# A change to a kernel

A Trainium2 kernel in raw Bass. Each change is traced through the code before it is run; then its result is given, and at the end why.

## The inputs

From the reference program:

~~~python
D_MODEL = 1024
BATCH = 1
SEQ = 512
DEPTH = 1
D_MIX = D_MODEL
D_A = D_MIX // 2
D_B = D_MIX - D_A
N_HEADS_A = 8
HEAD_DIM_A = D_A // N_HEADS_A
N_GROUPS_B = 8
GROUP_DIM_B = D_B // N_GROUPS_B
CHUNK = 128
CONV_WIDTH = 31
D_IN = 2 * D_A + 2 * D_B
D_FF = -(-8 * D_MODEL // (3 * 256)) * 256
N_MOD = 6
EPS = 1e-6
DEPTH_2 = 2
HEAD_DIM = 64
FOX_HEADS = 8
NSA_HEADS = 8
NSA_KV_GROUPS = 2
NSA_GROUP_SIZE = NSA_HEADS // NSA_KV_GROUPS
CMP_BLOCK = 32
CMP_STRIDE = 16
SLC_BLOCK = 64
N_SELECT = 16
WINDOW = 512
Q_BLOCK = 128
POOL_WINDOWS = (2, 4, 8, 16)
POOL_GROUP = D_MODEL // len(POOL_WINDOWS)
FFN_HIDDEN = -(-8 * D_MODEL // (3 * 256)) * 256
RMS_EPS = 1e-6
NEG_INF = -1e30
BIG = 1e30
N_EVEN = (DEPTH_2 + 1) // 2
N_ODD = DEPTH_2 // 2
MIX_WIDTH = (FOX_HEADS + NSA_HEADS) * HEAD_DIM
KV_DIM = NSA_KV_GROUPS * HEAD_DIM
IN_COLS = sum(IN_SIZES)
_drawn_inputs = setup_inputs
def setup_inputs(seed=0):
    out = dict(first_inputs(seed))
    for name, value in second_inputs(seed + 1).items():
        if name != "x":
            out[name + "_2"] = value
    return out
def setup_inputs(seed=0):
    import zlib
    import numpy as np
    out = dict(_drawn_inputs(seed))
    spreads = {}
    factors = {'b_in': 4.644, 'a_ln_g': 4.483, 'a_ln_b': 8.0, 'b_conv_b': 4.27, 'b_gn_b': 6.684}
    for name, (base, spread) in spreads.items():
        noise = np.random.default_rng([zlib.crc32(name.encode()), seed]).standard_normal(out[name].shape)
        drawn = base * np.exp(spread * noise) if base else spread * noise
        out[name] = __import__('jax').numpy.asarray(drawn.astype(out[name].dtype))
    for name, factor in factors.items():
        out[name] = (out[name] * factor).astype(out[name].dtype)
    return out
~~~

## The kernel

This version passes the check below. Parts that the changes do not touch are left out, as marked.

~~~python
from contextlib import ExitStack
import numpy as np
import concourse.bass as bass
from concourse import mybir
F32 = mybir.dt.float32
F32R = mybir.dt.float32r
ALU = mybir.AluOpType
ACT = mybir.ActivationFunctionType
P = 128
S = 512
D = 1024
C = D // P
# ... lines 13 to 19 left out
CF = FF // P
KH = CF // 2
# ... lines 22 to 34 left out
COL = {}
_at = 0
for _n, _w in _SIZES:
    COL[_n] = _at
    _at += _w
NVEC = _at
ADA_N = 8
# ... lines 42 to 46 left out
G = {"w_out": 2, "ffi0": 11, "ffo0": 4, "att5": 2, "att6": 4, "att_out": 2, "ffi1": 11, "ffo1": 4,
     "pool": 1, "ffi2": 11, "ffo2": 4}
ROUND, N0, O0 = {}, {}, {}
LAG = 3
_r, _b, _o = R_P1 + 4, 16, 2 + 16
for _n in ("w_out", "ffi0", "ffo0", "att5", "att6", "att_out", "ffi1", "ffo1", "pool", "ffi2", "ffo2"):
    ROUND[_n], N0[_n], O0[_n] = _r, _b, _o
    _r += G[_n]
    _b += 0 if _n == "pool" else 4 * G[_n]
    _o += 8 if _n == "pool" else (2 if _n.startswith("ffo") else 4) * G[_n]
def build_program(nc, xT, vec, ada_w, w_in, w_out, ffi, ffo, ln_rows, ws, bs, att_w, att_out, bf, pe, w1, w2,
                  pool_w, f2i, f2o, outT):
    ctx = ExitStack()
    with ctx:
        def sb(name, shape, dt=F32):
            return ctx.enter_context(nc.sbuf_tensor(name, shape, dt))
        def sem(name):
            return ctx.enter_context(nc.semaphore(name))
        RAW = [sb(f"raw{i}", [P, KH * P]) for i in range(4)]
        WH = [sb(f"w_hi{i}", [P, KH * P], F32R) for i in range(2)]
        WL = [sb(f"w_lo{i}", [P, KH * P], F32R) for i in range(2)]
        X = sb("x_res", [P, C, S])
# ... lines 69 to 71 left out
        HH = sb("h_hi", [P, C, S], F32R)
        with ExitStack() as sub:
            HS = sub.enter_context(nc.sbuf_tensor("h_scratch", [P, C, S], F32))
        HL = sb("h_lo", [P, C, S], F32R)
        TMP = sb("tmp", [P, 2, S])
        TMP2 = sb("tmp2", [P, 2, S])
        VEC = sb("vec_sb", [P, NVEC])
        MOD = sb("mod", [P, 64])
        GS = sb("gs", [P, 3, C])
        PG = sb("pool_gs", [P, C])
        CACT = sb("c_act", [P, C])
        IDN = sb("ident", [P, P])
# ... lines 84 to 89 stand in the diff
        PS = [ctx.enter_context(nc.psum_tensor(f"bank{i}", [P, S], F32)) for i in range(2)]
        QB = ctx.enter_context(nc.psum_tensor("bank23", [P, 2, S], F32))
        TB = ctx.enter_context(nc.psum_tensor("bank45", [P, 2, S], F32))
# ... lines 93 to 99 stand in the diff
            U = lb("u_act", [P, CA, S])
            V = lb("v_act", [P, CA, S])
            Y = lb("y_pad", [P, CA, S + TAPS])
            SIG = lb("sig", [P, S])
            CV = lb("conv", [P, CA, S])
# ... lines 105 to 115 left out
            AAC = lb("ada_acc", [P, 2, D])
# ... lines 117 to 119 left out
            AWB = lb("ada_w", [P, 4, D])
            R8 = SIG[0:GB, :]
        with ExitStack() as life:
            def lb2(name, shape, dt=F32):
                return life.enter_context(nc.sbuf_tensor(name, shape, dt))
            with ExitStack() as sub:
                W1B = sub.enter_context(nc.sbuf_tensor("w1b", [P, 2, CMPB, P], F32))
            AH = lb2("ao_hi", [P, C, S], F32R)
            AL = lb2("ao_lo", [P, C, S], F32R)
# ... lines 129 to 162 left out
        with ExitStack() as life:
            def lb3(name, shape, dt=F32):
                return life.enter_context(nc.sbuf_tensor(name, shape, dt))
            FH = lb3("hid_hi", [P, CF, S], F32R)
            FL = lb3("hid_lo", [P, CF, S], F32R)
            M = lb3("m_out", [P, C, S])
            RQ = M[:, 0, :]
            SXM, SMM = HS[:, 6, :], HS[:, 7, :]
            TXM, TMM = HS[:, 2:4, :], HS[:, 4:6, :]
            LW, LACC = (M[:, 4 * i:4 * i + 4, :].rearrange("p (r a) s -> p r (a s)", r=2) for i in range(2))
        with ExitStack() as life:
            ZT = life.enter_context(nc.sbuf_tensor("pool_z_tok", [P, TC, D], F32))
        ld = [sem(f"raw_loaded{i}") for i in range(4)]
        whi, wlo, mm = sem("w_hi_ready"), sem("w_lo_ready"), sem("block_multiplied")
        ev = [sem(f"bank{i}_evacuated") for i in range(2)]
        raw_used = sem("raw_block_used")
        ld_ada = [sem(f"ada_block_loaded{i}") for i in range(4)]
        ada_used = sem("ada_block_added")
        ld_late = [sem(f"late_ada_loaded{i}") for i in range(2)]
# ... lines 182 to 187 stand in the diff
            "const_ready", "pool_chain", "c_ready", "mod_ready"))
        store_done = sem("store_done")
        ld_small = sem("att_vectors_loaded")
        wait_held = sem("wait_held")
        x_ready = sem("x_final")
        n_ms = sem("norm_mean_square")
        n_rs = sem("norm_power")
        n_dg = sem("norm_diagonal")
        n_rb = sem("norm_broadcast")
        n_sq = sem("norm_squares")
        n_used = sem("norm_squares_summed")
        n_acc = sem("norm_running_sum")
        n_t = sem("normed_chunk")
        n_hi = sem("normed_chunk_hi")
        n_lo = sem("normed_chunk_lo")
        n_xm = sem("x_times_m")
        n_xms = sem("x_times_m_summed")
        n_mms = sem("m_squares_summed")
        n_st = sem("next_mean_square_steps")
        rq_ready = sem("token_scale_in_sbuf")
        class Norm:
            def __init__(self, count, turn, at, n_acc_):
                self.count, self.turn = count, turn
                self.sq, self.used, self.acc, self.t, self.hi, self.lo = at
                self.acc_end = at[2] + n_acc_
        kinds = (("n1", C, 1, C - 1, C, C, C), ("nb", CA, 1, CA - 1, CA, CA, CA), ("na", CA, 1, CA - 1, CA, CA, CA),
                 ("n2", C, 1, C + 1, C, C, C), ("nf", C, 1, C + 1, C, 0, 0), ("q0", C, 1, C - 1, C, C, C),
# ... lines 215 to 217 left out
        nj, at = {}, [0] * 6
# ... lines 219 to 221 left out
        def split_hi(n, par, s, kc, rnd, first=False):
# ... lines 223 to 225 left out
            nc.scalar.activation(WH[par][:, 0:kc * P], RAW[s][:, 0:kc * P], ACT.Copy).then_inc(whi, 1)
# ... lines 227 to 237 left out
        def follow(name):
            return {"w_out": (C, ROUND["ffi0"]), "ffi0": (KH, ROUND["ffo0"]), "ffo0": (C, ROUND["att5"]),
                    "att5": (C, ROUND["att6"]), "att6": (C, ROUND["att_out"]), "att_out": (C, ROUND["ffi1"]),
                    "ffi1": (KH, ROUND["ffo1"]), "ffo1": None, "ffi2": (KH, ROUND["ffo2"]), "ffo2": None}[name]
        def kc_of(name):
            return KH if name.startswith("ffo") else C
        def phase_splits(name, eng, step, evac):
            kc, nxt = kc_of(name), follow(name)
            uniform = nxt is not None and nxt[0] == kc
            def body(g, last):
                for t in range(4):
                    n = N0[name] + 4 * g + t
# ... lines 250 to 253 left out
                    elif nxt is not None:
                        step(n + 2, t % 2, t - 2, nxt[0], nxt[1])
                    evac(g, t)
            groups(eng, G[name], uniform, body)
# ... lines 258 to 261 left out
        def block(n, par, kc, hi, lo, k0, bank, start, stop, ready=None, between=None):
            pe_ = nc.tensor
            pe_.wait_ge(wlo, n + 1)
            for k in range(kc):
                if ready is not None:
                    pe_.wait_ge(n_lo, ready + k + 1)
                w_h, w_l = WH[par][:, k * P:(k + 1) * P], WL[par][:, k * P:(k + 1) * P]
                pe_.matmul(bank[:, :], w_h, hi[:, k0 + k, :], start=start and k == 0, stop=False)
                pe_.matmul(bank[:, :], w_h, lo[:, k0 + k, :], start=False, stop=False)
                last = pe_.matmul(bank[:, :], w_l, hi[:, k0 + k, :], start=False, stop=stop and k == kc - 1)
                if between is not None and k < kc - 1:
                    between(k)
            last.then_inc(mm, 1)
        def pe_phase(name, hi, lo, ready):
            with nc.tensor.Fori(0, G[name]) as g:
                for t in range(4):
                    nc.tensor.wait_ge(ev[t % 2], O0[name] // 2 + 2 * g + t // 2)
                    block(N0[name] + 4 * g + t, t % 2, C, hi, lo, 0, PS[t % 2], True, True,
                          ready if t == 0 else None)
        def pe_phase_renewed(name, q):
            pe_, n = nc.tensor, N0[name]
            def part(t, k):
                w_h, w_l = WH[t][:, k * P:(k + 1) * P], WL[t][:, k * P:(k + 1) * P]
                pe_.matmul(PS[t][:, :], w_h, HH[:, k, :], start=k == 0, stop=False)
                pe_.matmul(PS[t][:, :], w_h, HL[:, k, :], start=False, stop=False)
                return pe_.matmul(PS[t][:, :], w_l, HH[:, k, :], start=False, stop=k == C - 1)
            for step in range(C + LAG):
                if step < C:
                    if step == 0:
                        pe_.wait_ge(ev[0], O0[name] // 2)
                        pe_.wait_ge(wlo, n + 1)
                    pe_.wait_ge(n_lo, q.lo + step + 1)
# ... lines 294 to 296 left out
                if step >= LAG:
                    if step == LAG:
                        pe_.wait_ge(ev[1], O0[name] // 2)
# ... lines 300 to 304 left out
            def later(g, t):
                nc.tensor.wait_ge(ev[t % 2], O0[name] // 2 + 2 * g + t // 2)
                block(N0[name] + 4 * g + t, t % 2, C, HH, HL, 0, PS[t % 2], True, True)
            for t in (2, 3):
                later(0, t)
# ... lines 310 to 323 stand in the diff
                m = nc.tensor.matmul(NS[:, i:i + 1], ACC[:, i * P:(i + 1) * P], ONE[:, 0:1], start=True, stop=True)
            m.then_inc(n_used, 1)
        def pe_bcast(nj_, bank=None):
            nc.tensor.wait_ge(n_dg, nj_.turn)
            nc.tensor.matmul((RB if bank is None else bank)[:, :], ONE[:, :], DG, start=True, stop=True).then_inc(n_rb, 1)
        def pe_sum_cross(nj_, js):
            nc.tensor.wait_ge(n_xms, 9 * js + 9)
            nc.tensor.wait_ge(n_mms, 9 * js + 9)
            for a, acc in enumerate((SXM, SMM)):
                for i in range(TC):
                    m = nc.tensor.matmul(NS[:, 4 + 4 * a + i:5 + 4 * a + i], acc[:, i * P:(i + 1) * P], ONE[:, 0:1],
                                         start=True, stop=True)
            m.then_inc(n_used, 1)
        def pe_bcast_next(nj_):
            nc.tensor.wait_ge(n_dg, nj_.turn)
            nc.tensor.matmul(RB2[:, :], ONE[:, :], DG, start=True, stop=True).then_inc(n_rb, 1)
# ... lines 340 to 346 left out
        def diag(nj_, col):
            nc.vector.wait_ge(n_rs, nj_.count)
# ... lines 349 to 364 left out
        def pool_rsqrt(nj_):
            nc.gpsimd.wait_ge(n_ms, nj_.count)
            nc.gpsimd.tensor_tensor(STAT[:, 4:8], STAT[:, 0:4], NHALF[:, 0:4], ALU.pow).then_inc(n_rs, 1)
        def pool_rsqrt_next(nj_):
            nc.gpsimd.wait_ge(n_ms, nj_.count)
# ... lines 370 to 378 left out
        def pool_sum(nj_, K, sq):
            nc.gpsimd.wait_ge(n_sq, nj_.sq + 1)
            for k in range(1, K):
                nc.gpsimd.wait_ge(n_sq, nj_.sq + k + 1)
                if k > 1:
                    nc.gpsimd.wait_ge(n_acc, nj_.acc + k - 1)
                nc.gpsimd.tensor_tensor(ACC, sq(k), sq(0) if k == 1 else ACC, ALU.add).then_inc(n_acc, 1)
        def act_parts(nj_, K, k0=0, shift=None, behind=None):
            for k in range(K):
                nc.scalar.wait_ge(n_t, nj_.t + k + 1)
                if shift is None:
                    nc.scalar.activation(HH[:, k0 + k, :], TMP[:, k % 2, :], ACT.Copy).then_inc(n_hi, 1)
# ... lines 391 to 395 left out
        def dve_parts(nj_, K, src, gain, k0=0, shift=None, bank=None, between=None, before_low=None):
            nc.vector.wait_ge(n_rb, nj_.turn)
            def low(k):
                nc.vector.wait_ge(n_hi, nj_.hi + k + 1)
                hi = HH[:, k0 + k, :].bitcast(F32)
                if shift is None:
                    nc.vector.tensor_tensor(HL[:, k0 + k, :], TMP[:, k % 2, :], hi, ALU.subtract).then_inc(n_lo, 1)
# ... lines 403 to 405 left out
            for k in range(K):
                if k >= 2:
                    nc.vector.wait_ge(n_lo, nj_.lo + k - 1)
                nc.vector.scalar_tensor_tensor(TMP[:, k % 2, :], src(k), gain(k),
                                               (RB if bank is None else bank)[:, :], ALU.mult, ALU.mult).then_inc(n_t, 1)
# ... lines 411 to 421 left out
        def dve_gated(nj_, name, m, b, gate0):
# ... lines 423 to 428 left out
            nc.vector.wait_ge(n_acc, nj_.acc + m[0] + 1)
            nc.vector.tensor_tensor(ACC, ACC, TMP[:, b, :], ALU.add).then_inc(n_acc, 1)
        def act_gated(nj_, name, m, b, half):
            nc.scalar.wait_ge(ev[b], O0[name] // 2 + half + 1)
            nc.scalar.activation(TMP[:, b:b + 1, :], X[:, bass.ds(m, 1), :], ACT.Square).then_inc(n_sq, 1)
        def act_m(nj_, name, m, b, done, gain, js):
# ... lines 435 to 437 left out
            nc.scalar.wait_ge(n_acc, nj_.acc + m)
            if js is None:
                nc.scalar.activation(TMP[:, b, :], PS[b][:, :], ACT.Square).then_inc(ev[b], 1)
            else:
                nc.scalar.wait_ge(n_mms, 9 * js + m + 1)
                nc.scalar.activation(TMP[:, b, :], PS[b][:, :], ACT.Square)
                nc.scalar.activation(TMM[:, b, :], PS[b][:, :], ACT.Square, scale=gain).then_inc(ev[b], 1)
# ... lines 445 to 455 left out
        def dve_m(nj_, name, m, b, half, js):
            nc.vector.wait_ge(ev[b], O0[name] // 2 + half + 1)
            nc.vector.wait_ge(n_acc, nj_.acc + m + 1)
# ... lines 459 to 473 left out
        def dve_renew(r, q, js, xs, gain, use, spread=True, under_power=None, under_broadcast=None):
# ... lines 475 to 495 left out
        def dve_low(q, xs, gain):
            def use(k):
                nc.vector.wait_ge(n_hi, q.hi + k + 1)
# ... lines 499 to 501 left out
        def act_renewed(q, js, xs, gain):
            for k in range(C):
                nc.scalar.wait_ge(xs, k + 1)
                nc.scalar.activation(HH[:, k, :], X[:, k, :], ACT.Copy, scale=gain(k)).then_inc(n_hi, 1)
            nc.scalar.wait_ge(n_rb, q.turn)
            nc.scalar.activation(RQ, RB2[:, :], ACT.Copy).then_inc(rq_ready, 1)
        ff = [{k: sem(f"ffn{j}_{k}") for k in ("silu", "hid", "hid_hi", "hid_lo")} for j in range(3)]
        xs = [sem(f"x_renewed{j}") for j in range(5)]
        def act_ffi(name, s, g, t):
            j, o = 2 * g + t // 2, O0[name] // 2 + 2 * g + t // 2
            if t % 2 == 0:
                nc.scalar.wait_ge(mm, N0[name] + 4 * g + t + 1)
                nc.scalar.activation(TMP[:, t // 2, :], PS[0][:, :], ACT.Silu).then_inc(ev[0], 1)
            else:
                nc.scalar.wait_ge(ev[1], o + 1)
                nc.scalar.activation(FH[:, bass.ds(j, 1), :], TMP2[:, t // 2:t // 2 + 1, :],
                                     ACT.Copy).then_inc(s["hid_hi"], 1)
        def act_ffi_scaled(name, s, g, t):
            j = 2 * g + t // 2
            if t % 2 == 0:
                nc.scalar.wait_ge(ev[0], O0[name] // 2 + j + 1)
                nc.scalar.activation(TMP[:, t // 2, :], TMP[:, t // 2, :], ACT.Silu).then_inc(s["silu"], 1)
            else:
                nc.scalar.wait_ge(s["hid"], j + 1)
                nc.scalar.activation(FH[:, bass.ds(j, 1), :], TMP2[:, t // 2:t // 2 + 1, :],
                                     ACT.Copy).then_inc(s["hid_hi"], 1)
        def dve_ffi_scaled(name, s, g, t, rq):
            j = 2 * g + t // 2
            nc.vector.wait_ge(mm, N0[name] + 4 * g + t + 1)
# ... lines 531 to 533 left out
            else:
                nc.vector.wait_ge(s["silu"], j + 1)
                nc.vector.wait_ge(wlo, N0[name] + 4 * g + t + 2)
                nc.vector.tensor_tensor(TMP2[:, t // 2, :], TMP[:, t // 2, :], PS[1][:, :],
                                        ALU.mult).then_inc(ev[1], 1)
                nc.vector.wait_ge(ev[1], O0[name] // 2 + j + 1)
                nc.vector.tensor_tensor(TMP2[:, t // 2, :], TMP2[:, t // 2, :], RQ, ALU.mult).then_inc(s["hid"], 1)
                nc.vector.wait_ge(s["hid_hi"], j + 1)
                nc.vector.tensor_tensor(FL[:, bass.ds(j, 1), :], TMP2[:, t // 2:t // 2 + 1, :],
                                        FH[:, bass.ds(j, 1), :].bitcast(F32), ALU.subtract).then_inc(s["hid_lo"], 1)
        def dve_ffi(name, s, g, t):
            j, o = 2 * g + t // 2, O0[name] // 2 + 2 * g + t // 2
            if t % 2 == 1:
                nc.vector.wait_ge(mm, N0[name] + 4 * g + t + 1)
                nc.vector.wait_ge(ev[0], o + 1)
                nc.vector.wait_ge(wlo, N0[name] + 4 * g + t + 2)
# ... lines 550 to 552 left out
                nc.vector.tensor_tensor(FL[:, bass.ds(j, 1), :], TMP2[:, t // 2:t // 2 + 1, :],
                                        FH[:, bass.ds(j, 1), :].bitcast(F32), ALU.subtract).then_inc(s["hid_lo"], 1)
        j1 = {k: sem("p1_" + k) for k in (
            "y", "yp0", "yp1", "wc", "cv", "tap", "vt", "vtc", "bn", "bna", "msv", "rsv", "ln1", "ln", "conv", "gm", "xc", "sq", "var", "v32", "sd", "rc",
            "r8t", "r8", "gb", "gx", "yb", "sp", "ya1", "ya")}
        a5 = {k: sem("a5_" + k) for k in (
            "xf", "abs", "ex", "lnx", "lf", "cs", "cr", "ctc", "ngt", "ngc", "hc", "g0", "g1t", "g1", "kc2", "kcf",
            "vcf", "vct", "vctc", "vt", "vtc")}
        a6 = {k: sem("a6_" + k) for k in (
            "sel", "stg", "fvt", "fvc", "qk", "sc", "cs", "ex", "cm", "rc", "nm", "tr", "pt", "pv", "oh", "ol")}
        p10 = {k: sem("pool_" + k) for k in ("window", "z", "zt", "out")}
# ... lines 564 to 572 left out
        def _(sp):
            sp.dma_start(VEC[:, :], vec).then_inc(ld_vec, 16)
            def load(s, src, width):
                sp.dma_start(RAW[s][:, 0:width], src).then_inc(ld[s], 16)
# ... lines 577 to 600 left out
            def ada_loads(end):
                while loaded[0] < end:
                    i = loaded[0]
                    sp.wait_ge(ada_used, i - 3)
# ... lines 605 to 623 left out
            for t in range(4):
                sp.wait_ge(wlo, N0["w_out"] + t + 1)
                load(t, w_out[4 + t], C * P)
                ada_loads(min(sum(ADA_STEPS[:17 + t]) + 4, ADA_B))
            def stream(name, src, width, base=0, first=0):
                with sp.Fori(first, G[name]) as g:
                    for s in range(4):
                        sp.wait_ge(wlo, N0[name] + 4 * g + s - 3)
                        load(s, src[bass.ds(base + 4 * g + s, 1), :, :].rearrange("a p n -> (a p) n"), width)
            stream("ffi0", ffi, C * P)
            stream("ffo0", ffo, KH * P)
# ... lines 635 to 638 left out
            stream("ffo1", f2o, KH * P)
            for s in range(4):
                sp.wait_ge(wlo, N0["ffi2"] - 3 + s)
# ... lines 642 to 646 left out
            stream("ffo2", f2o, KH * P, base=16)
# ... lines 648 to 652 left out
        def _(pool):
            cnt = [0]
            def chain(ins):
                cnt[0] += 1
                ins.then_inc(pool_chain, 1)
                pool.wait_ge(pool_chain, cnt[0])
            chain(pool.memset(IDN[:, :], 0.0))
# ... lines 660 to 665 stand in the diff
            chain(pool.memset(GSEL[:, :], 0.0))
            for h in range(2):
                chain(pool.memset(GSEL[64 * h:64 * h + 64, h:h + 1], 1.0 / 64))
            chain(pool.memset(SELG[:, :, :], 0.0))
            sg = SELG[:, :, :].rearrange("g c (h d) -> g c h d", h=2)
            chain(pool.affine_select(out=sg, in_=sg, compare_op=ALU.not_equal, fill=1.0, base=0,
                                     pattern=[[-2, CA], [-1, 2], [0, 64]], channel_multiplier=1))
            chain(pool.memset(Y[:, :, 0:TAPS - 1], 0.0))
            chain(pool.memset(Y[:, :, S + TAPS - 1:S + TAPS], 0.0))
            chain(pool.tensor_tensor(D32[:, :], IDN[:, 0:32], IDN[:, 32:64], ALU.add))
            for t in (2, 3):
                chain(pool.tensor_tensor(D32[:, :], D32[:, :], IDN[:, 32 * t:32 * t + 32], ALU.add))
            pool.memset(ONE[:, :], 1.0).then_inc(const_ready, 1)
# ... lines 679 to 682 left out
            def conv_tiles(c):
                w = VEC[:, COL["conv_w"] + 32 * c:COL["conv_w"] + 32 * c + 32]
# ... lines 685 to 694 left out
            pool.affine_select(out=WS[:, :, :], in_=WS[:, :, :], compare_op=ALU.is_ge, fill=0.0, base=0,
                               pattern=[[0, HA], [1, P]], channel_multiplier=-1).then_inc(const_ready, 1)
            pool.wait_ge(j1["msv"], 1)
            pool.tensor_tensor(STAT[:, 12:16], STAT[:, 8:12], NHALF[:, :], ALU.pow).then_inc(j1["rsv"], 1)
            for q, sq in (("nb", lambda k: Y[:, k, 0:S]), ("na", sq_p1)):
# ... lines 700 to 706 stand in the diff
            for i in range(2):
                late_load(i, ada_w[ADA_A + ADA_B + i])
            for i in range(ADA_C):
                w, acc = LW[:, i % 2, :], LACC[:, i // C, :]
                pool.wait_ge(ld_late[i % 2], 16 * (i // 2 + 1))
                pool.tensor_scalar(w, w, CACT[:, i % C:i % C + 1], None, ALU.mult).then_inc(late_mul, 1)
                pool.wait_ge(late_mul, i + 1)
                if i:
                    pool.wait_ge(late_used, i)
                pool.tensor_tensor(acc, w, acc, ALU.add).then_inc(late_used, 1)
                if i + 2 < ADA_C:
                    pool.wait_ge(late_used, i + 1)
# ... lines 719 to 725 left out
            chain(pool.memset(W1B[:, :, :, :], 0.0))
            chain(pool.memset(W2B[:, :, :], 0.0))
# ... lines 728 to 731 left out
            chain(pool.iota(DM[:, :], pattern=[[1, S]], base=-(S - P), channel_multiplier=-1,
                            allow_small_or_imprecise_dtypes=True))
            chain(pool.affine_select(out=DM[:, :], in_=DM[:, :], compare_op=ALU.is_ge, fill=NEG, base=S - P,
                                     pattern=[[-1, S]], channel_multiplier=1))
            chain(pool.iota(DC[:, :, :], pattern=[[-P, TC], [16, NCMP]], base=CMPB - 1, channel_multiplier=-1,
                            allow_small_or_imprecise_dtypes=True))
            chain(pool.affine_select(out=DC[:, :, :], in_=DC[:, :, :], compare_op=ALU.is_ge, fill=NEG,
# ... lines 739 to 746 left out
            chain(pool.memset(SI[:, :], 0.0))
            for r in range(4):
                chain(pool.affine_select(out=SI[:, :], in_=SI[:, :], compare_op=ALU.not_equal, fill=-1.0, base=-32 * r,
                                         pattern=[[-1, NH]], channel_multiplier=1))
            for h in range(NH):
                chain(pool.memset(SL[:, h:h + 1], 2.0 ** -(h + 1)))
# ... lines 753 to 755 left out
            pool.wait_ge(ff[1]["hid_lo"], CF)
            for g in range(4):
                w, pair_ = 2 ** (g + 1), PA[:, :, g, :]
                chain(pool.memset(pair_, 1.0 / w))
                for c in range(w - 1):
                    chain(pool.memset(PA[:, 0, g, c:c + 1], 1.0 / (c + 1)))
                chain(pool.affine_select(out=pair_, in_=pair_, compare_op=ALU.is_ge, fill=0.0, base=0,
                                         pattern=[[0, 2], [1, 144]], channel_multiplier=-1))
                chain(pool.affine_select(out=pair_, in_=pair_, compare_op=ALU.is_ge, fill=0.0, base=w - 1,
                                         pattern=[[0, 2], [-1, 144]], channel_multiplier=1))
                for v in range(2):
                    ins = pool.tensor_tensor(PA[:, v, g, 0:P], PA[:, v, g, 0:P], IDN[:, :], ALU.subtract)
# ... lines 768 to 774 left out
        @blk.tensor
        def _(pe_):
            def ada_sums(j, bank, sem_, count):
                pe_.wait_ge(sem_, count)
                for k in range(C):
# ... lines 780 to 785 stand in the diff
            ada_sums(0, PS[5], raw_used, C)
            pe_bcast(nj["n1"])
            ada_sums(1, PS[5], raw_used, 2 * C)
            def first_two(n, bank_count, order, ready, at=None):
                def part(t, k, e):
                    w_h, w_l = WH[t][:, k * P:(k + 1) * P], WL[t][:, k * P:(k + 1) * P]
                    pe_.matmul(PS[t][:, :], w_h, HH[:, k, :], start=e == 0, stop=False)
                    pe_.matmul(PS[t][:, :], w_h, HL[:, k, :], start=False, stop=False)
                    return pe_.matmul(PS[t][:, :], w_l, HH[:, k, :], start=False, stop=e == C - 1)
                for step in range(C + LAG):
# ... lines 796 to 800 left out
                    if at is not None:
                        at(step)
                    if step < C:
# ... lines 804 to 806 left out
                        pe_.wait_ge(n_lo, ready + step + 1)
# ... lines 808 to 887 left out
            first_two(0, 1, range(C), nj["n1"].lo)
            for n in range(2, 16):
                pe_.wait_ge(ev[n % 2], n // 2 + 1)
                block(n, n % 2, C, HH, HL, 0, PS[n % 2], True, True, None, lambda k: inside(n, k))
                if n in (5, 7, 9):
                    conv((n - 3) // 2)
                for e in {6: (0,), 8: (1, 2), 10: (3,)}.get(n, ()):
                    group_mean(e)
# ... lines 896 to 903 stand in the diff
            def other_half(step):
                if step == 3:
                    pe_sum(nj["na"])
                if step == 4:
                    pe_bcast(nj["na"])
            first_two(N0["w_out"], O0["w_out"] // 2, (4, 5, 6, 7, 0, 1, 2, 3), nj["nb"].lo, other_half)
# ... lines 910 to 924 stand in the diff
            pe_bcast(nj["q0"])
            def lin(name, g, t, ready=None, between=None):
                pe_.wait_ge(ev[t % 2], O0[name] // 2 + 2 * g + t // 2)
                block(N0[name] + 4 * g + t, t % 2, C, HH, HL, 0, PS[t % 2], True, True, ready, between)
            lin("att5", 0, 0, nj["q0"].lo)
            lin("att5", 0, 1)
            lin("att5", 0, 2)
            pe_.wait_ge(ev[1], O0["att5"] // 2 + 1)
# ... lines 933 to 938 left out
            def v_turn(dst, bank, wait_for, cnt, done, src):
                pe_.wait_ge(wait_for, cnt)
                for i in range(TC):
                    m = pe_.transpose(bank[:, i * P:(i + 1) * P], src[:, i * P:(i + 1) * P], IDN[:, :])
                m.then_inc(done, 1)
            v_turn(VST, PS[4], ev[1], O0["att5"] // 2 + 3, a5["vt"], VF)
            pe_.wait_ge(ld_att, 16 * 4)
            for kv in range(2):
                pe_.wait_ge(ev[kv], O0["att5"] // 2 + 2)
# ... lines 948 to 954 left out
            def lin_step(name, j, k, first=None, last=None):
                t, n = j % 2, N0[name] + j
                hi, lo = (AH, AL) if name == "att_out" else (HH, HL)
                if first is None:
                    first, last = k == 0, k == C - 1
                if first:
                    pe_.wait_ge(ev[t], O0[name] // 2 + j // 2)
# ... lines 962 to 982 left out
            def fv_turn(it):
                pe_.wait_ge(ev[0], O0["att6"] // 2 + 2 * it + 2)
# ... lines 985 to 991 left out
            def qk(it, x):
# ... lines 993 to 997 left out
                if kind == "fox" and x == 0:
                    pe_.wait_ge(ev[1], O0["att6"] // 2 + 2 * it + 1)
                if kind == "cmp":
                    pe_.wait_ge(ev[1], O0["att6"] // 2 + 2 * it + 2)
# ... lines 1002 to 1039 left out
            def pv(it, x):
# ... lines 1041 to 1047 left out
                bank = PS[6] if kind == "fox" else PS[7]
# ... lines 1049 to 1116 left out
            def pool_windows(g):
                pe_.wait_ge(p10["window"], g + 1)
                pe_.wait_ge(p10["zt"], TC * (g + 1))
                for mo in range(2):
                    pe_.wait_ge(ev[mo], O0["pool"] // 2 + g)
# ... lines 1122 to 1140 left out
        def _(act):
            act.wait_ge(ld_vec, 16)
            act.activation(CACT[:, :], VEC[:, COL["c"]:COL["c"] + C], ACT.Silu).then_inc(c_ready, 1)
# ... lines 1144 to 1160 left out
            def before_block(n):
# ... lines 1162 to 1172 left out
                if n == 12:
                    act.wait_ge(j1["v32"], 1)
                    act.activation(R32[:, 1, :], R32[:, 0, :], ACT.Sqrt).then_inc(j1["sd"], 1)
                    for i in range(TC):
                        act.wait_ge(j1["vt"], i + 1)
                        act.activation(VT[:, i, :], (PS[2], PS[3], PS[4], PS[7])[i][:, :], ACT.Copy).then_inc(j1["vtc"], 1)
                    act.wait_ge(j1["r8t"], 1)
                    act.activation(R8[:, :], NS[0:GB, :], ACT.Copy).then_inc(j1["r8"], 1)
                if n == 14:
                    for c in range(CA):
                        group_silu(c)
# ... lines 1184 to 1189 stand in the diff
                    split_hi(n + 2, n % 2, (n + 2) % 4, C, R_P1 + (n + 2) // 4)
                elif n == 14:
                    split_hi(n + 2, n % 2, n - 14, C, ROUND["w_out"])
                act.wait_ge(mm, n + 1)
                b, c = n % 2, n // 2
# ... lines 1195 to 1199 left out
                            act.wait_ge(j1["y"], c)
                        act.activation(SIG[:, :], PS[1][:, :], ACT.Sigmoid, bias=vcol("b_in", n)).then_inc(ev[1], 1)
                elif n < 12:
                    if n == 8:
                        act.wait_ge(j1["y"], CA)
# ... lines 1205 to 1210 stand in the diff
                    act.activation(sq_p1(3), YA[:, 3, :], ACT.Square).then_inc(n_sq, 1)
                    split_hi(17, 1, 1, C, ROUND["w_out"])
            act_parts(nj["nb"], CA, k0=CA, behind=last_square)
            act_parts(nj["na"], CA)
# ... lines 1215 to 1221 stand in the diff
            act_parts(nj["q0"], C)
            def evac5(g, t):
                act.wait_ge(mm, N0["att5"] + 4 * g + t + 1)
                bank, b = PS[t % 2], t % 2
                if (g, t) == (0, 0):
                    act.wait_ge(ld_small, 16 * 3)
                    act.activation(LX, bank[0:NH, :], ACT.Identity, bias=BF[:, 0:1]).then_inc(ev[b], 1)
# ... lines 1229 to 1232 left out
                elif (g, t) == (0, 1):
                    act.activation(NG, bank[0:3 * NH, :], ACT.Sigmoid).then_inc(ev[b], 1)
                elif (g, t) == (1, 0):
                    act.activation(KS[:, :], bank[:, :], ACT.Copy).then_inc(ev[b], 1)
                elif (g, t) == (1, 1):
                    act.activation(VF[:, :], bank[:, :], ACT.Copy).then_inc(ev[b], 1)
                    act.wait_ge(a5["vt"], 1)
                    act.activation(VST[:, :, :], PS[4][:, :].rearrange("p (a b) -> p a b", a=TC), ACT.Copy).then_inc(a5["vtc"], 1)
                elif (g, t) == (1, 2):
                    act.activation(KW[:, :], bank[:, :], ACT.Copy).then_inc(ev[b], 1)
                elif (g, t) == (1, 3):
                    act.activation(VF[:, :], bank[:, :], ACT.Copy).then_inc(ev[b], 1)
# ... lines 1245 to 1247 left out
            for g in range(2):
                for t in range(4):
                    split_hi(N0["att5"] + 4 * g + t + 2, t % 2, (t + 2) % 4, C, ROUND["att5"] + g + (t >= 2))
                    evac5(g, t)
            def cmp_tail(sl):
                if sl == 3:
                    for kv in range(2):
                        act.wait_ge(a5["g1t"], kv + 1)
                        act.activation(G1[:, kv, :], PS[2 + kv][:, 128:128 + NCMP], ACT.Copy).then_inc(a5["g1"], 1)
                elif sl == 6:
                    for kv in range(2):
                        act.wait_ge(a5["kc2"], kv + 1)
                        act.activation(KCF[:, kv, :], PS[2 + kv][:, 256:256 + NCMP], ACT.Copy).then_inc(a5["kcf"], 1)
                elif sl == 9:
                    act.wait_ge(a5["vct"], 1)
                    act.activation(VCT[:, :], PS[2][0:NCMP, 384:384 + P], ACT.Copy).then_inc(a5["vctc"], 1)
                    act.wait_ge(a5["vt"], 2)
                    act.activation(VWT[:, :, :], PS[5][:, :].rearrange("p (a b) -> p a b", a=TC), ACT.Copy).then_inc(a5["vtc"], 1)
            def att_block(j):
# ... lines 1267 to 1270 left out
                act.activation(dst[:, :], PS[t % 2][:, :], ACT.Copy, scale=(1.0, 0.125)[t in (0, 3)]).then_inc(ev[t % 2], 1)
            def take(it, x):
# ... lines 1273 to 1279 left out
                act.activation(dst[:, :, 0:L], TB[0:rows, :, 0:L], ACT.Copy).then_inc(a6["pt"], 1)
# ... lines 1281 to 1297 left out
            def out_hi(it, b):
                act.wait_ge(a6["pv"], NP_ * it + (NP_ if b else FOX_END))
                act.activation(AH[:, it + 4 * b, :], PS[6 + b][:, :], ACT.Copy).then_inc(a6["oh"], 1)
            for p in range(5):
                it = p - 1
                for sl in range(SLOTS):
                    if p == 0:
                        cmp_tail(sl)
                    else:
                        if sl == 0:
# ... lines 1308 to 1310 left out
                            act.activation(FVT[:, :, :], TB[:, 0, :].rearrange("p (a b) -> p a b", a=TC),
                                           ACT.Copy).then_inc(a6["fvc"], 1)
# ... lines 1313 to 1345 left out
            def pool_scaled(g):
                act.wait_ge(n_rs, nj["q2"].count)
# ... lines 1348 to 1352 left out
            def pool_squares(o):
# ... lines 1354 to 1358 left out
                if o >= 2:
                    act.wait_ge(n_acc, nj["r3"].acc + o)
# ... lines 1361 to 1372 left out
            phase_splits("ffi2", act, act_step, lambda g, t: act_ffi_scaled("ffi2", ff[2], g, t))
            m_phase("ffo2", "r4", 56)
        @blk.vector
        def _(dve):
            dve.wait_ge(c_ready, 1)
            for i in range(ADA_A):
# ... lines 1379 to 1382 left out
                if k == 0:
                    dve.tensor_scalar(AAC[:, j, :], RAW[i % 4][:, 0:D], CACT[:, 0:1], None, ALU.mult).then_inc(raw_used, 1)
                else:
                    dve.scalar_tensor_tensor(AAC[:, j, :], RAW[i % 4][:, 0:D], CACT[:, k:k + 1], AAC[:, j, :], ALU.mult,
                                             ALU.add).then_inc(raw_used, 1)
                if i == ADA_A - 4:
                    dve.wait_ge(const_ready, 1)
                    dve_diag(nj["n1"], D)
            split_lo(0, 0, 0, C)
            dve.wait_ge(ada_sum, 2)
            dve.tensor_tensor(MOD[:, 0:16], PS[5][:, 0:16], VEC[:, COL["ada_b"]:COL["ada_b"] + 16], ALU.add).then_inc(mod_ready, 2)
            dve.wait_ge(mod_ready, 2)
            def gain(slot, scale0, norm):
                return dve.scalar_tensor_tensor(GS[:, slot, :], MOD[:, scale0:scale0 + C], 1.0,
                                                VEC[:, COL[norm]:COL[norm] + C], ALU.add, ALU.mult)
            gain(0, 8, "norm1").then_inc(mod_ready, 1)
            dve.wait_ge(mod_ready, 3)
            dve_parts(nj["n1"], C, lambda k: X[:, k, :], lambda k: GS[:, 0, k:k + 1], shift=lambda k: MOD[:, k:k + 1],
                      between=lambda k: split_lo(1, 1, 1, C) if k == 1 else None)
            def ada_add(i):
                j, k = divmod(i, C)
                dve.wait_ge(ld_ada[i % 4], 16 * (i // 4 + 1))
# ... lines 1405 to 1411 stand in the diff
                                             ALU.mult, ALU.add).then_inc(ada_used, 1)
            def group_bank(c):
                return PS[4] if c in (0, 3) else PS[7]
            def tap(k):
                w = VEC[:, COL["conv_1"] + k:COL["conv_1"] + k + 1]
# ... lines 1417 to 1423 left out
                elif k < TAPS:
                    ins = dve.scalar_tensor_tensor(dst, Y[:, 0, k:k + S], w, dst, ALU.mult, ALU.add)
                else:
                    ins = dve.tensor_tensor(CV[:, 0, :], CV[:, 0, :], ACC, ALU.add)
# ... lines 1428 to 1509 left out
            dve_parts(nj["nb"], CA, lambda k: CV[:, k, :], lambda k: vcol("on_b", k), k0=CA, bank=PS[4], between=beside,
# ... lines 1511 to 1513 left out
            dve_clear_acc(nj["n2"])
            dve.wait_ge(ada_sum, 3)
            dve.tensor_tensor(MOD[:, 16:24], PS[5][:, 16:24], VEC[:, COL["ada_b"] + 16:COL["ada_b"] + 24], ALU.add).then_inc(mod_ready, 1)
            dve.tensor_tensor(PG[:, :], VEC[:, COL["pool_s"]:COL["pool_s"] + C],
                              VEC[:, COL["norm_g2"] + 40:COL["norm_g2"] + 48], ALU.mult).then_inc(mod_ready, 1)
            dve.wait_ge(mod_ready, 5)
            for n in range(C):
# ... lines 1521 to 1526 stand in the diff
            dve.wait_ge(mod_ready, 6)
            gain(1, 32, "norm2").then_inc(mod_ready, 1)
            dve_diag(nj["n2"], D, mean=False)
# ... lines 1530 to 1544 stand in the diff
            dve_diag(nj["nf"], D)
            dve.wait_ge(n_rb, nj["nf"].turn)
            for k in range(C):
                if k >= 2:
                    dve.wait_ge(xs[0], k - 1)
                dve.scalar_tensor_tensor(TMP[:, k % 2, :], X[:, k, :], GS[:, 2, k:k + 1], RB[:, :], ALU.mult,
                                         ALU.mult).then_inc(n_t, 1)
                dve.wait_ge(n_t, nj["nf"].t + k + 1)
                dve.tensor_scalar(X[:, k, :], TMP[:, k % 2, :], MOD[:, 48 + k:49 + k], None, ALU.add).then_inc(xs[0], 1)
            dve_mean(nj["q0"], D)
            dve.wait_ge(n_ms, nj["q0"].count)
            dve.tensor_copy(STAT[:, 8:12], STAT[:, 0:4])
            dve_diag(nj["q0"], D, mean=False)
            dve.wait_ge(xs[0], C)
            dve_parts(nj["q0"], C, lambda k: X[:, k, :], lambda k: vcol("norm_g2", k))
            def evac5(g, t):
                done_n = N0["att5"] + 4 * g + t + 1
                if (g, t) == (0, 0):
                    dve.wait_ge(ev[0], O0["att5"] // 2 + 1)
# ... lines 1564 to 1706 left out
            dve.wait_ge(ff[1]["hid_lo"], CF)
# ... lines 1708 to 1710 left out
            def pool_sums(o):
                b = o % 2
                dve.wait_ge(ev[b], O0["pool"] // 2 + o // 2 + 1)
# ... lines 1714 to 1718 left out
                dve.wait_ge(n_acc, nj["r3"].acc + o + 1)
# ... lines 1720 to 1733 left out
            dve.wait_ge(ff[2]["hid_lo"], CF)
# ... lines 1735 to 1798 left out
~~~

## The check

Each version is built for the chip and then run in the instruction-level simulator with its race detector on. The run must end, and the outputs must be finite and agree with the reference within bounds. A version can fail by a data race, a semaphore race, a deadlock, NaN or inf, wrong values, a read of memory that it has not written, or a refusal by the build. The simulator fills memory that was never written with NaN and refuses most reads of bytes that still belong to an earlier tile. The race detector takes semaphore waits and drains, with what follows from them, as order. Queue order serves between TensorE's matmuls and transposes, except in the row-tile case below; on another engine it does not order a compute instruction's write after an earlier compute instruction's read, whatever the distance. It also counts as data races, when nothing orders them, two engines on one PSUM bank and 32-partition quadrant, reads included; two matmuls from different row tiles of one tiling mode into one bank and quadrant; and two Pool instructions in which different Q7 cores both read or both write the same 16 partitions, the cores being counted from each operand's start partition. A wait on an engine's compute instruction covers its earlier compute instructions. Most reads of SBUF or PSUM bytes last written under another tensor's name are refused, padding included.

## Change 1, to the kernel above

~~~diff
--- before.py
+++ after.py
@@ -84,6 +84,8 @@
         ONE = sb("ones", [P, P])
         STAT = sb("stat", [P, 16])
         NHALF = sb("nhalf", [P, 4])
+        SEL4 = sb("row_group", [P, 4])
+        AE = [RAW[3][:, D:D + 2 * P], RAW[2][:, D:D + 2 * P]] + [HS[:, 0, 2 * P * i:2 * P * i + 2 * P] for i in range(2)]
         ACC = TMP2[:, 0, :]
         DG = TMP2[:, 1, :]
         LX, LA, LE, NG = TMP[0:NH, 0, :], TMP[0:NH, 1, :], TMP2[0:NH, 0, :], TMP2[0:3 * NH, 1, :]
@@ -93,7 +95,7 @@
         PS += [QB[:, 0, :], QB[:, 1, :], TB[:, 0, :], TB[:, 1, :]]
         PS += [ctx.enter_context(nc.psum_tensor(f"bank{i}", [P, S], F32)) for i in (6, 7)]
         NS, RB, RB2 = PS[6], PS[7], PS[5]
-        PAD = sb("pad_to_row", [P, 21])
+        PAD = sb("pad_to_row", [P, 17])
         with ExitStack() as life:
             def lb(name, shape, dt=F32):
                 return life.enter_context(nc.sbuf_tensor(name, shape, dt))
@@ -182,6 +184,7 @@
         late_mul, late_used = sem("late_ada_multiplied"), sem("late_ada_added")
         ada_mul = sem("ada_block_multiplied")
         ada_sum = sem("ada_vector_summed")
+        ada_row, ada_flat = sem("ada_rows_summed"), sem("ada_rows_in_sbuf")
         ld_x, ld_vec, ld_ln, ld_ws, ld_bs, ld_att = (sem(n) for n in (
             "x_loaded", "vec_loaded", "ln_loaded", "ws_loaded", "bs_loaded", "att_const_loaded"))
         const_ready, pool_chain, c_ready, mod_ready = (sem(n) for n in (
@@ -310,14 +313,21 @@
             with nc.tensor.Fori(1, G[name]) as g:
                 for t in range(4):
                     later(g, t)
-        def pe_down(name, hid_ready):
-            with nc.tensor.Fori(0, G[name]) as g:
+        def pe_down(name, hid_ready, behind_first=None):
+            def down(g, t):
+                if t % 2 == 0:
+                    nc.tensor.wait_ge(ev[t // 2], O0[name] // 2 + g)
+                nc.tensor.wait_ge(hid_ready, KH * (t % 2 + 1))
+                block(N0[name] + 4 * g + t, t % 2, KH, FH, FL, KH * (t % 2), PS[t // 2],
+                      t % 2 == 0, t % 2 == 1)
+            if behind_first is not None:
                 for t in range(4):
-                    if t % 2 == 0:
-                        nc.tensor.wait_ge(ev[t // 2], O0[name] // 2 + g)
-                    nc.tensor.wait_ge(hid_ready, KH * (t % 2 + 1))
-                    block(N0[name] + 4 * g + t, t % 2, KH, FH, FL, KH * (t % 2), PS[t // 2],
-                          t % 2 == 0, t % 2 == 1)
+                    down(0, t)
+                    if t == 0:
+                        behind_first()
+            with nc.tensor.Fori(0 if behind_first is None else 1, G[name]) as g:
+                for t in range(4):
+                    down(g, t)
         def pe_sum(nj_):
             nc.tensor.wait_ge(n_acc, nj_.acc_end)
             for i in range(TC):
@@ -660,6 +670,9 @@
             chain(pool.affine_select(out=IDN[:, :], in_=IDN[:, :], compare_op=ALU.not_equal, fill=1.0, base=0,
                                      pattern=[[-1, P]], channel_multiplier=1))
             chain(pool.memset(NHALF[:, :], -0.5))
+            chain(pool.memset(SEL4[:, :], 0.0))
+            for g in range(4):
+                chain(pool.memset(SEL4[32 * g:32 * g + 32, g:g + 1], 1.0 / 32))
             chain(pool.memset(GD[:, :], 0.0))
             for h in range(2):
                 chain(pool.memset(GD[64 * h:64 * h + 64, 64 * h:64 * h + 64], 1.0 / 64))
@@ -700,7 +713,7 @@
                 pool_sum(nj[q], CA, sq)
                 pool_rsqrt(nj[q])
             pool_rsqrt(nj["n2"])
-            pool.wait_ge(ada_sum, 6)
+            pool.wait_ge(ada_row, 4)
             chain(pool.memset(LACC, 0.0))
             def late_load(i, src):
                 pool.dma_start(LW[:, i % 2, :], src).then_inc(ld_late[i % 2], 16)
@@ -780,6 +793,20 @@
                     acc = (AAC[:, j % 2, :] if j < ADA_N - 2 else LACC[:, j - ADA_N + 2, :])[:, k * P:(k + 1) * P]
                     m = pe_.matmul(bank[:, C * j + k:C * j + k + 1], acc, ONE[:, 0:1],
                                    start=True, stop=True)
+                m.then_inc(ada_sum, 1)
+            def ada_rows(j, sem_, count):
+                pe_.wait_ge(sem_, count)
+                acc = AAC[:, j % 2, :] if j < ADA_N - 2 else LACC[:, j - ADA_N + 2, :]
+                bank = PS[4] if j == ADA_N - 1 else PS[5]
+                for g in range(4):
+                    m = pe_.matmul(bank[32 * g:32 * g + 32, P:3 * P].rearrange("p (c m) -> p c m", c=2), ONE[:, 0:32],
+                                   acc.rearrange("p (c g m) -> p g c m", c=2, g=4)[:, g], start=True, stop=True)
+                m.then_inc(ada_row, 1)
+            def ada_turn(j):
+                pe_.wait_ge(ada_flat, j - 1)
+                for c in range(2):
+                    m = pe_.matmul(PS[5][:, C * j + 4 * c:C * j + 4 * c + 4], AE[max(j - 4, 0)][:, c * P:(c + 1) * P],
+                                   SEL4[:, :], start=True, stop=True)
                 m.then_inc(ada_sum, 1)
             pe_.wait_ge(const_ready, 1)
             pe_sum(nj["n1"])
@@ -896,8 +923,9 @@
                 for e in {7: (0,), 9: (1, 2), 11: (3,)}.get(n, ()):
                     group_var(e)
                 if n in (7, 13):
-                    j = 2 + n // 13
-                    ada_sums(j, PS[5], ada_used, C * (j - 1))
+                    ada_rows(2 + n // 13, ada_used, C * (1 + n // 13))
+                if n in (9, 15):
+                    ada_turn(2 + n // 15)
                 if n in (12, 13):
                     group_scale(2 * (n - 12))
                     group_scale(2 * (n - 12) + 1)
@@ -910,15 +938,20 @@
             for n in range(2, C):
                 pe_.wait_ge(ev[n % 2], O0["w_out"] // 2 + n // 2)
                 block(N0["w_out"] + n, n % 2, C, HH, HL, 0, PS[n % 2], True, True)
+                if n == 4:
+                    ada_rows(4, ada_used, C * 3)
                 if n == 6:
-                    ada_sums(4, PS[5], ada_used, C * 3)
+                    ada_turn(4)
             pe_sum(nj["n2"])
             pe_bcast(nj["n2"])
-            ada_sums(5, PS[5], ada_used, C * 4)
+            ada_rows(5, ada_used, C * 4)
             pe_phase("ffi0", HH, HL, nj["n2"].lo)
-            for j in range(2):
-                ada_sums(ADA_N - 2 + j, PS[5], late_used, C * (j + 1))
-            pe_down("ffo0", ff[0]["hid_lo"])
+            ada_rows(6, late_used, C)
+            ada_rows(7, late_used, 2 * C)
+            def last_turns():
+                for j in (5, 6, 7):
+                    ada_turn(j)
+            pe_down("ffo0", ff[0]["hid_lo"], last_turns)
             pe_sum(nj["nf"])
             pe_bcast(nj["nf"])
             pe_sum(nj["q0"])
@@ -1184,6 +1217,9 @@
                     act_squares(nj["nb"], CA, lambda k: CV[:, k, :], lambda k: act.wait_ge(j1["yb"], k + 1), lambda k: Y[:, k, 0:S])
                 if n == 15:
                     act_squares(nj["na"], 3, lambda k: YA[:, k, :], lambda k: act.wait_ge(j1["ya"], k + 1), sq_p1)
+            def ada_flatten(j):
+                act.wait_ge(ada_row, j - 1)
+                act.activation(AE[max(j - 4, 0)], (PS[4] if j == ADA_N - 1 else PS[5])[:, P:3 * P], ACT.Copy).then_inc(ada_flat, 1)
             for n in range(16):
                 before_block(n)
                 if n < 14:
@@ -1205,6 +1241,8 @@
                     act.activation(V[:, n - 8, :], PS[b][:, :], ACT.Gelu, bias=vcol("b_in", n)).then_inc(ev[b], 1)
                 else:
                     act.activation(U[:, n - 12, :], PS[b][:, :], ACT.Gelu, bias=vcol("b_in", n)).then_inc(ev[b], 1)
+                if n in (8, 14):
+                    ada_flatten(2 + n // 14)
             def last_square(k):
                 if k == 1:
                     act.wait_ge(j1["ya"], CA)
@@ -1215,7 +1253,10 @@
             phase_splits("w_out", act, act_step,
                          lambda g, t: act_gated(nj["n2"], "w_out", 4 * g + t, t % 2, 2 * g + t // 2))
             act_parts(nj["n2"], C, shift=lambda k: MOD[:, 24 + k:25 + k])
+            ada_flatten(5)
             phase_splits("ffi0", act, act_step, lambda g, t: act_ffi("ffi0", ff[0], g, t))
+            ada_flatten(6)
+            ada_flatten(7)
             phase_splits("ffo0", act, act_step,
                          lambda g, t: act_gated(nj["nf"], "ffo0", 2 * g + t // 2, t // 2, g) if t % 2 else None)
             act_squares(nj["q0"], C, lambda k: X[:, k, :], lambda k: act.wait_ge(xs[0], k + 1), sq_m)
@@ -1405,7 +1446,10 @@
                 if i:
                     dve.wait_ge(ada_used, i)
                 if k == 0:
-                    dve.wait_ge(ada_sum, j + 1)
+                    if j < 2:
+                        dve.wait_ge(ada_sum, j + 1)
+                    else:
+                        dve.wait_ge(ada_row, j - 1)
                     dve.tensor_scalar(AAC[:, j % 2, :], AWB[:, i % 4, :], CACT[:, 0:1], None, ALU.mult).then_inc(ada_used, 1)
                 else:
                     dve.scalar_tensor_tensor(AAC[:, j % 2, :], AWB[:, i % 4, :], CACT[:, k:k + 1], AAC[:, j % 2, :],
@@ -1521,6 +1565,9 @@
                 split_lo(N0["w_out"] + n + 2, n % 2, (n + 2) % 4, C)
                 dve_gated(nj["n2"], "w_out", (n, N0["w_out"] + n + 1), n % 2, 16)
                 ada_step(16 + n)
+                if n == 5:
+                    dve.wait_ge(ada_row, 3)
+                    dve.tensor_copy(AE[0], PS[5][:, P:3 * P]).then_inc(ada_flat, 1)
             dve.wait_ge(ada_sum, 5)
             dve.tensor_tensor(MOD[:, 24:40], PS[5][:, 24:40], VEC[:, COL["ada_b"] + 24:COL["ada_b"] + 40], ALU.add).then_inc(mod_ready, 1)
             dve_mean(nj["n2"], D)
@@ -1530,15 +1577,13 @@
             dve.wait_ge(mod_ready, 7)
             dve_parts(nj["n2"], C, lambda k: X[:, k, :], lambda k: GS[:, 1, k:k + 1],
                       shift=lambda k: MOD[:, 24 + k:25 + k])
-            dve.wait_ge(ada_sum, 6)
-            dve.tensor_tensor(MOD[:, 40:48], PS[5][:, 40:48], VEC[:, COL["ada_b"] + 40:COL["ada_b"] + 48], ALU.add).then_inc(mod_ready, 1)
             phase_splits("ffi0", dve, dve_step, lambda g, t: dve_ffi("ffi0", ff[0], g, t))
             dve.wait_ge(ff[0]["hid_lo"], CF)
             dve.wait_ge(ada_sum, ADA_N)
-            dve.tensor_tensor(MOD[:, 48:64], PS[5][:, 48:64], VEC[:, COL["ada_b"] + 48:COL["ada_b"] + 64], ALU.add).then_inc(mod_ready, 1)
+            dve.tensor_tensor(MOD[:, 40:64], PS[5][:, 40:64], VEC[:, COL["ada_b"] + 40:COL["ada_b"] + 64], ALU.add).then_inc(mod_ready, 1)
+            dve.wait_ge(mod_ready, 8)
+            gain(2, 56, "normf").then_inc(mod_ready, 1)
             dve.wait_ge(mod_ready, 9)
-            gain(2, 56, "normf").then_inc(mod_ready, 1)
-            dve.wait_ge(mod_ready, 10)
             dve_clear_acc(nj["nf"])
             phase_splits("ffo0", dve, dve_step, lambda g, t: dve_gated(
                 nj["nf"], "ffo0", (2 * g + t // 2, N0["ffo0"] + 4 * g + t + 1), t // 2, 40) if t % 2 else None)
~~~

### Trace

1. Hunks in order.
 - New `SEL4` [P,4]. `AE` has four views: `RAW[3]` and `RAW[2]` columns 1024:1280, and `HS[:, 0, 0:256]` and `HS[:, 0, 256:512]`.
 - `PAD` goes from 21 to 17 columns.
 - New semaphores `ada_row` and `ada_flat`.
 - `pe_down` gains `behind_first`; group 0 is peeled and a callback follows its block 0.
 - Pool sets `SEL4` to 1/32 per quadrant. Pool's wait before clearing `LACC` becomes `ada_row` 4.
 - PE gains `ada_rows` (banks 5 and 4, columns 128:384) and `ada_turn` (bank 5, columns 8j to 8j+8).
 - The PE calls move: rows at n=7, 13, then w_out n=4, before ffi0 and after it; turns at n=9, 15, w_out n=6, and turns 5, 6, 7 behind ffo0 block 0.
 - ACT gains `ada_flatten` for j=2, 3, 5, 6, 7. DVE gains the copy for j=4.
 - DVE `ada_add` waits on `ada_row`. The MOD[40:48] add merges into 40:64, and the `mod_ready` waits become 8 and 9.

2. Space. `SEL4` adds 4 columns of fp32 and `PAD` gives back 4, so 16 bytes go each way. The sum of the declared sizes is unchanged.

3. Arithmetic. `ada_rows` with stationary `ONE[:, 0:32]` puts the column sum of `acc` for element c*512+g*128+m on all 32 partitions of quadrant g, at column 128+c*128+m. N is 256, inside one bank. `ada_turn` computes lhsT.T @ SEL4: out[m, g] is the sum over quadrant g of 32 equal rows times 1/32. It lands at column 8j+4c+g, the place where k=4c+g stood before. M=32 outputs start at 0/32/64/96, legal column tiles. The values agree if the operands survive.

4. Counts. `ada_row` takes 1 for j=2 up to 6 for j=7, and `ada_flat` the same. Both `ada_row, j - 1` and `ada_flat, j - 1` match. For `mod_ready`, the value before was 7 at `dve_parts(nj["n2"]...)`. The removed add drops one increment, so the merged add gives 8 and the gain gives 9, which match the new waits. `ada_sum` still reaches 8. The removed wait for `ada_sum` 6 is covered by the wait for `ADA_N`.

5. Do the early `AE[0]` views survive? FF=2816, so CF=22, KH=11 and a RAW slot is 1408 columns. w_in, w_out and ffi loads use `C * P`=1024 columns, below 1024:1280. The ada loads into RAW are read as `0:D`. `AE[0]` carries j=2, 3, 4, all turned before w_out ends, so none of the printed loads before ffo0 reaches it. For reuse, `ada_turn(2)` at n=9 precedes block 10, and ACT's flatten(3) at n=14 follows `act.wait_ge(mm, n + 1)`=15. DVE's copy for j=4 follows `ada_row` 3, itself queued on PE after turn 3. That reuse closes.

6. Does `AE[1]` survive from flatten(5) to turn(5)? ACT writes `RAW[2][:, 1024:1280]` at `ada_flatten(5)`, ahead of ffi0. PE reads it only in `last_turns`, called after `down(0, 0)` of ffo0.
 Between them stand 44 ffi0 blocks, whose loads `stream("ffi0", ffi, C * P)` stay in 0:1024. Then comes `stream("ffo0", ffo, KH * P)`, which loads 1408 columns.
 Its trip g=0, s=2 waits for `wlo` at N0+4*0+2-3 = N0-1, where N0 is `N0["ffo0"]`. Then `load(2, ...)` writes `RAW[2][:, 0:1408]`, with columns 1024:1280 inside.

7. Is that load held behind turn(5)? Block N0 begins with `pe_.wait_ge(wlo, n + 1)`, i.e. N0+1, which is later than the N0-1 that releases the load. Turn(5) follows block N0 on PE. The sync queue waits on nothing that PE signals after turn(5) before issuing this load. The reverse order is absent too: turn(5) waits only for `ada_flat` 4, block N0 and its `hid_ready`, `ev` values, and none implies that `ld[2]` has received this load's increment. So a DMA write and a TensorE read of the same SBUF bytes have no order. In practice the load is issued around the last ffi0 block, so turn(5) would often multiply down-projection weights instead of the row sums.

8. Are the `HS` views safe? `HS` shares its bytes with `HL`. Flatten(6) follows ACT's last ffi0 evacuation, which waits for `ev[1]` of the last block, which DVE raised after `mm` for it. PE has thus finished `HL` chunk 0. The write and the later read both use the `h_scratch` name. `SXM`, `SMM`, `TXM` and `TMM` use chunks 2 to 7. These views are clean.

9. Bank 5 around the same place. `ada_rows(6)` writes bank 5 and flatten(6) on ACT reads columns 128:384. Turn(5) writes bank 5 columns 40:48 after waiting only `ada_flat` 4, which is flatten(5). Flatten(6) brings 5. Does block N0 order it? It needs `wlo` N0+1, from DVE splits that follow the splits ACT issued within ffi0's `phase_splits`, before flatten(6), plus `hid_lo` 11 and the last ffi0 `ev[0]`. None covers flatten(6). The Trainium skill's PSUM page says a TensorE write and a ScalarE read in one bank and quadrant collide even at disjoint columns. Here is a second unordered pair, on all four quadrants.

10. Other neighbours. `ada_rows(7)` goes to bank 4 while flatten(6) reads bank 5: different banks. `ada_rows(6)` against flatten(5)'s read of bank 5: ffi0's `ev[0]` increments on ACT follow flatten(5), and PE waits on them. Closed. No cycle appears: the flattens wait for rows that PE issues before ffo0, and the turns wait for flattens ahead of ffo0 on ACT.

11. Weighing. The build has nothing printed to refuse, and no deadlock shows. Two unordered accesses exist around the first ffo0 block: the 1408-column load of `RAW[2]` against turn(5)'s read of `AE[1]`, and turn(5)'s write to bank 5 against flatten(6)'s read. Missing order holds on every schedule. The overwritten row sums would also give wrong values, but the race detector should speak before the outputs are compared. The forecast is a data race.

Verdict before the run: it fails with a data race (chance of passing: 4 in 100).

### Result

The version failed with a data race.

~~~text
RaceCondition: Single-core race (core 0)
READ(raw2) without proper synchronization with prior op WRITE(raw2) that updates raw_loaded2 to 352, but this READ only waited on raw_loaded2 >= 336. The prior op is SDMA packets on HWDGE queue of SP (qSPDynamicHW) engines 0,1,2,3,4,5,6,7,8,9,10,11,12,13,14,15 (#148 on engine 0).
Prior Instruction I-330 :  SP DMACopy out=[dt.float32@raw2_set:[[1408, 128], [1, 1408]], R64[SP_bcreg0_lo:SP_bcreg0_hi]] in=[dt.float32@in_ffo_set:R[SP_tmp_328][[1408, 128], [1, 1408]], R64[SP_bcreg0_lo:SP_bcreg0_hi]] queue=qSPDynamicHW mode=Copy oob_is_err=True cce_op=AluOpType.bypass single_packet=False ant_dge_precooked=True  update:S[raw_loaded2]+=16
Current Instruction I-2234 :  PE Matmult wait:S[ada_rows_in_sbuf]>=4 out=[dt.float32@bank45_set+552:[[1024, 128], [1, 4]]] in=[dt.float32@row_group_set:[[4, 128], [1, 4]], dt.float32@raw2_set+1024:[[1408, 128], [1, 128]]] start_tensor_calc=True stop_tensor_calc=True tile_size=(128, 128) tile_position=(0, 0) 
Prior Instruction Traceback:
  File 
~~~

## Trying a fix

Steps 6 and 7 found it. Instruction I-2234 is `ada_turn(5)`: `ada_rows_in_sbuf` >= 4, bank offset 552 = 512 + 40, `raw2` from column 1024. I-330 is the 1408-column `ffo0` load that brings `raw_loaded2` to 352. Step 9's bank 5 pair involves the same turn.

~~~diff
--- before.py
+++ after.py
@@ -946,9 +946,10 @@
             pe_bcast(nj["n2"])
             ada_rows(5, ada_used, C * 4)
+            ada_turn(5)
             pe_phase("ffi0", HH, HL, nj["n2"].lo)
             ada_rows(6, late_used, C)
             ada_rows(7, late_used, 2 * C)
             def last_turns():
-                for j in (5, 6, 7):
+                for j in (6, 7):
                     ada_turn(j)
             pe_down("ffo0", ff[0]["hid_lo"], last_turns)
~~~

With `ada_turn(5)` ahead of `ffi0`, later `mm` counts, which likely gate the splits, carry its read of `raw2` to the `wlo` wait before the load. It also precedes `ada_rows(6)`, so flatten(6) follows its bank 5 write. `ada_sum` still reaches 8. TensorE now waits for flatten(5), which needs rows already issued and `act_parts`, so no cycle shows. The turns of 6 and 7, not reached before, remain the main risk. Chance of passing: 88 in 100.

The patched version passed the check.

The passing run confirms that turn(5) is now ordered before the load and that no second fault stopped the check; the patched version was not run on a chip. The diff has one hunk, so its effect on the bank 5 pair was not tested alone. The forecast's "likely gate the splits" guesses at left-out lines. The patch cures the fault. It gives up an overlap: ffi0 block 0, which took `n_lo` chunk by chunk, now starts after flatten(5), itself behind all of `act_parts(nj["n2"], ...)`. A turn after a peeled ffi0 block 0 would also come before the load.

## Why change 1 failed

The rule comes from the check: semaphore waits or drains, with what follows from them, must order a DMA write and an engine's read of the same bytes. Before the change nothing was parked in the raw slots: `ada_sums(5, PS[5], ada_used, C * 4)` read `AAC` directly, before ffi0. The same call left no ScalarE read of bank 5 that a later sum could meet.

The hazard would be real on a chip too. The load is released before ffo0 block 0. The Trainium skill's DMA page says that a DMA engine does not itself wait on semaphores and that any wait happens on the issuing sequencer, and no wait there covers turn(5). PE could multiply weights instead of sums (not run).

The trace in hindsight. The forecast was right, and by the reported cause. Steps 6 and 7 decided it and hold. Recounted, the columns, the `wlo` value, the 44 blocks and the `mod_ready` values hold.

Step 9's second pair, turn(5) writing bank 5 against `ada_flatten(6)` reading it, stands in the code but is not in the message. The patched version lacks it: turn(5) precedes `ada_rows(6)` on PE, and the flatten waits for those rows. Turn(6) waits for flatten(6) and can overlap `ada_flatten(7)`, which reads bank 4. The pass supports the closures of steps 8 and 10 in the simulator. Step 9's reading of where the split for N0 is issued rests partly on left-out lines of `phase_splits`.

To carry over. When scratch data is parked in the unused tail of a streamed buffer, find the first later load that reaches any byte of the scratch. Then check that the waits before that load, with what follows from them, put it after the last read of the scratch.
